# A change to a kernel

A Trainium2 kernel in Tile for eight cores. Each change is traced through the code before it is run; then its result is given, and at the end why.

## The inputs

From the reference program:

~~~python
D_MODEL = 2048
BATCH = 1
SEQ = 256
DEPTH = 2
N_MIXERS = 2
N_SSD_LAYERS = (DEPTH + 1) // 2
N_FOX_LAYERS = DEPTH // 2
EPS = 1e-6
SSD_EXPAND = 2
SSD_D_INNER = SSD_EXPAND * D_MODEL
SSD_HEAD_DIM = 64
SSD_N_HEADS = SSD_D_INNER // SSD_HEAD_DIM
SSD_N_GROUPS = 8
SSD_HEADS_PER_GROUP = SSD_N_HEADS // SSD_N_GROUPS
SSD_D_STATE = 128
SSD_CONV_K = 4
SSD_CHUNK = 128
SSD_CONV_DIM = SSD_D_INNER + 2 * SSD_N_GROUPS * SSD_D_STATE
SSD_IN_DIM = SSD_D_INNER + SSD_CONV_DIM + SSD_N_HEADS
FOX_N_HEADS = 16
FOX_HEAD_DIM = 128
FOX_WIDTH = FOX_N_HEADS * FOX_HEAD_DIM
FOX_IN_DIM = 3 * FOX_WIDTH + FOX_N_HEADS
FOX_Q_BLOCK = 128
FFN_HIDDEN = int(math.ceil(8 * D_MODEL / 3 / 256) * 256)
PLE_DIM = 256
kernel_name = "hybrid_ssd_fox_sandwich_ple"
~~~

The reference program's inputs, by name, type and shape, before any split over the cores:

~~~text
x: bfloat16 [1, 256, 2048]
p: bfloat16 [2, 1, 256, 256]
norm_mix_pre: bfloat16 [2, 2048]
norm_mix_post: bfloat16 [2, 2048]
norm_ffn_pre: bfloat16 [2, 2048]
norm_ffn_post: bfloat16 [2, 2048]
ssd_w_in: bfloat16 [1, 2048, 10304]
ssd_conv_w: bfloat16 [1, 4, 6144]
ssd_conv_b: bfloat16 [1, 6144]
ssd_dt_bias: bfloat16 [1, 64]
ssd_a_log: bfloat16 [1, 64]
ssd_d: bfloat16 [1, 64]
ssd_norm_w: bfloat16 [1, 4096]
ssd_w_out: bfloat16 [1, 4096, 2048]
fox_w_in: bfloat16 [1, 2048, 6160]
fox_b_f: bfloat16 [1, 16]
fox_w_out: bfloat16 [1, 2048, 2048]
ffn_w_gate: bfloat16 [2, 2048, 5632]
ffn_w_up: bfloat16 [2, 2048, 5632]
ffn_w_down: bfloat16 [2, 5632, 2048]
ple_w_proj: bfloat16 [2, 256, 2048]
ple_norm: bfloat16 [2, 2048]
ple_w_gate: bfloat16 [2, 2048, 2048]
~~~

## The kernel

This version passes the check below. Parts that the changes do not touch are left out, as marked.

~~~python
from concourse import mybir
import concourse.bass as bass
import concourse.tile as tile
F32 = mybir.dt.float32
BF = mybir.dt.bfloat16
ACT = mybir.ActivationFunctionType
ALU = mybir.AluOpType
MUL, ADD, SUB, MAX, MIN = ALU.mult, ALU.add, ALU.subtract, ALU.max, ALU.min
AX = mybir.AxisListType.X
GRP = [list(range(8))]
EPS = 1e-6
ALL = ("core_a", "core_b", "hbm")
D = 2048
RING = 10
def input_shard_spec():
    return {
        "ssd_dt_bias": (None, ALL),
        "ssd_a_log": (None, ALL),
        "ssd_d": (None, ALL),
        "ssd_norm_w": (None, ALL),
        "ssd_w_out": (None, ALL, None),
        "fox_b_f": (None, ALL),
# ... lines 23 to 30 left out
def kernel(tc, ins, outs):
    nc = tc.nc
    out = outs[0]
    V, S, T, P, Q = nc.vector, nc.scalar, nc.tensor, nc.gpsimd, nc.sync
    from contextlib import ExitStack
    with ExitStack() as es:
        cp = es.enter_context(tc.sbuf_pool(name="const", bufs=1))
# ... lines 38 to 41 left out
        ep = early.enter_context(tc.sbuf_pool(name="early", bufs=1))
        pp = es.enter_context(tc.psum_pool(name="ps", bufs=1))
        cur = [0]
        def mm(shape, dt=F32, name="mm"):
            return pp.tile(shape, dt, name=name, tag=f"mm{cur[0]}", bufs=2)
        def tp(shape, name="tp"):
            return pp.tile(shape, BF, name=name, tag=f"tp{cur[0]}", bufs=1)
        def sm(shape, name="sm"):
            return pp.tile(shape, F32, name=name, tag=f"sm{cur[0]}", bufs=1)
        def kt(shape, dt_, name, bufs=1):
            return kp.tile(shape, dt_, name=name, tag=f"{name}_{cur[0]}", bufs=bufs)
        land = [ap.tile([128, D], BF, name=f"land{b}") for b in range(2)]
        ag = [ap.tile([128, 8, 256], BF, name=f"ag{b}") for b in range(2)]
        ag2 = [ap.tile([128, 8, 256], BF, name=f"ag2{b}") for b in range(2)]
        h3c = [ap.tile([128, 256], F32, name=f"h3c{b}") for b in range(2)]
        hsh = [ap.tile([128, 256], F32, name=f"hsh{b}") for b in range(2)]
        pst = ap.tile([128, 8, 4], F32, name="pst")
        fss = [ap.tile([128, 8], F32, name=f"fss{b}") for b in range(2)]
# ... lines 60 to 64 left out
        def send(dst, src, **kw):
            s = cc.sems[nsem[0]]
            nsem[0] += 1
            inc = cc.remote_dma_broadcast_einops(dst, src, remote_sem=s, **kw)
            cc.wait_inc(s, inc, acquire=[dst])
        es.enter_context(tc.manual_schedule())
        pidq = Q.partition_id()
        x = ins["x"]
        xt = [kp.tile([128, D], BF, name=f"xt{b}", tag=f"part_{b}", bufs=1) for b in range(2)]
        npre = cp.tile([16, 128], BF, name="npre")
        Q.dma_start(out=npre[:], in_=ins["norm_mix_pre"][0, :].rearrange("(k p) -> k p", p=128))
        for b in range(2):
            Q.dma_start(out=xt[b][:], in_=x[0, b * 128:(b + 1) * 128, :])
        def ring(shape, name):
            return wp.tile(shape, BF, name=name, tag="ring", bufs=RING)
        win = ins["ssd_w_in"][0].rearrange("(k p) c -> p k c", p=128)
        w_dt = cp.tile([128, 16, 8], BF, name="w_dt")
        w_xbc, w_z = [], []
        def load_x(n):
            t = ring([128, 16, 256], f"w_x{n}")
            for g in range(0, 16, 8):
                ks = slice(g, g + 8)
                Q.dma_start(out=t[:, ks, :], in_=win[:, ks, bass.ds(pidq * 512 + 4096 + n * 256, 256)])
            w_xbc.append(t)
        Q.dma_start(out=w_dt[:], in_=win[:, :, bass.ds(pidq * 8 + 10240, 8)])
        load_x(0)
        cw = ep.tile([5, 768], BF, name="cw")
        cwd, cbd = ins["ssd_conv_w"], ins["ssd_conv_b"]
        for o, n, c0, st in ((0, 512, 0, 512), (512, 128, 4096, 128), (640, 128, 5120, 128)):
            Q.dma_start(out=cw[0:1, o:o + n], in_=cbd[0:1, bass.ds(pidq * st + c0, n)])
            Q.dma_start(out=cw[1:5, o:o + n], in_=cwd[0, :, bass.ds(pidq * st + c0, n)])
        def bc(src_row, n, name):
            t = cp.tile([128, n], BF, name=name)
            Q.dma_start(out=t[:], in_=src_row.partition_broadcast(128))
            return t
        dtb = bc(ins["ssd_dt_bias"][0, :], 8, "dtb")
        alog = bc(ins["ssd_a_log"][0, :], 8, "alog")
        dsk = bc(ins["ssd_d"][0, :], 8, "dsk")
        snw = cp.tile([4, 128], BF, name="snw")
        Q.dma_start(out=snw[:], in_=ins["ssd_norm_w"][0, :].rearrange("(k p) -> k p", p=128))
        t = ring([128, 16, 256], "w_bc")
        for n in range(2):
            Q.dma_start(out=t[:, :, n * 128:(n + 1) * 128], in_=win[:, :, bass.ds(pidq * 128 + 8192 + n * 1024, 128)])
        w_bc = t
        load_x(1)
        w_xbc.append(w_bc)
        for n in range(2):
            t = ring([128, 16, 256], f"w_z{n}")
            Q.dma_start(out=t[:], in_=win[:, :, bass.ds(pidq * 512 + n * 256, 256)])
            w_z.append(t)
        def rows2(src, name, spans):
            res = []
            for n in range(0, len(spans), 2):
                t = ring([128, 2, D], f"{name}{n}")
                for q in range(2):
                    r, m = spans[n + q]
                    for c in range(0, D, 1024):
                        Q.dma_start(out=t[0:m, q, c:c + 1024], in_=src[r:r + m, c:c + 1024])
                    res.append(t[0:m, q, :])
            return res
        def kpieces(name, n, cuts, load):
            res = []
            for lo, hi in zip(cuts, cuts[1:]):
                t = ring([128, hi - lo, n], f"{name}{lo}")
                load(t, lo, hi)
                res += [t[:, k, :] for k in range(hi - lo)]
            return res
        def load_gu(i):
            res = [[[None] * 16 for _ in range(2)] for _ in range(2)]
            vs = [ins[nm][i].rearrange("(k p) c -> p k c", p=128) for nm in ("ffn_w_gate", "ffn_w_up")]
            for lo in range(0, 32, 11):
                for m in range(2):
# ... lines 137 to 147 left out
        def load_dn(i):
            spans = [(n * 352 + c * 128, 96 if c == 2 else 128) for n in range(2) for c in range(3)]
            return rows2(ins["ffn_w_down"][i], f"w_dn{i}", spans)
        def load_pg(i):
            t = ring([128, 16, 256], f"w_pg{i}")
            v = ins["ple_w_gate"][i].rearrange("(k p) c -> p k c", p=128)
            for k in range(0, 16, 2):
                Q.dma_start(out=t[:, k:k + 2, :], in_=v[:, k:k + 2, :])
            return t
        w_so = rows2(ins["ssd_w_out"][0], "w_so", [(g * 128, 128) for g in range(4)])
        hf = [ap.tile([128, 256], F32, name=f"hf{b}") for b in range(2)]
        h0 = []
        for b in range(2):
            t = ap.tile([128, 256], BF, name=f"h0{b}")
            Q.dma_start(out=t[:], in_=x[0, bass.ds(pidq * 16 + b * 128, 16), :].rearrange("t (j f) -> (t j) f", f=256))
            h0.append(t)
        w8 = ep.tile([8, 6, 256], BF, name="w8")
# ... lines 165 to 170 left out
        for i in range(2):
            t = ep.tile([128, 2, 256], BF, name=f"w_pp{i}")
            Q.dma_start(out=t[:], in_=ins["ple_w_proj"][i].rearrange("(k p) c -> p k c", p=128))
            w_pp.append(t)
            t = ep.tile([128, 2, 256], BF, name=f"p_tm{i}")
            Q.dma_start(out=t[:], in_=ins["p"][i, 0].rearrange("(b p) c -> p b c", p=128))
            p_tm.append(t)
        plw = [bc(ins["ple_norm"][i, :], 256, f"plw{i}") for i in range(2)]
        mpw = bc(ins["norm_mix_pre"][1, bass.ds(pidq * 256, 256)], 256, "mpw")
        bfb = bc(ins["fox_b_f"][0, :], 2, "bfb")
        fin = ins["fox_w_in"][0].rearrange("(k p) c -> p k c", p=128)
        w_ff = cp.tile([128, 16, 2], BF, name="w_ff")
        w_gu = [load_gu(0)]
        w_dn = [load_dn(0)]
        w_pg = [load_pg(0)]
        Q.dma_start(out=w_ff[:], in_=fin[:, :, bass.ds(pidq * 2 + 6144, 2)])
        def load_fi(t, lo, hi):
            for s in (2, 0, 1):
                Q.dma_start(out=t[:, :, s * 256:(s + 1) * 256],
                            in_=fin[:, lo:hi, bass.ds(pidq * 256 + s * 2048, 256)])
        w_fi = kpieces("w_fi", 768, (0, 4, 8, 12, 16), load_fi)
        w_fo = rows2(ins["fox_w_out"][0], "w_fo", [(0, 128), (128, 128)])
        w_gu.append(load_gu(1))
        w_dn.append(load_dn(1))
        w_pg.append(load_pg(1))
        onesb = cp.tile([128, 128], BF, name="onesb")
        V.memset(onesb[:], 1.0)
        ident = cp.tile([128, 128], BF, name="ident")
        P.affine_select(out=ident[:], in_=onesb[:], pattern=[[-1, 128]], compare_op=ALU.is_equal,
                        fill=0.0, base=0, channel_multiplier=1)
        onesf = cp.tile([128, 128], F32, name="onesf")
        V.memset(onesf[:], 1.0)
        negh = cp.tile([128, 1], F32, name="negh")
        V.memset(negh[:], -0.5)
        halfrow = cp.tile([1, 256], BF, name="halfrow")
        V.memset(halfrow[:], 0.5)
        zb = cp.tile([128, 128], BF, name="zb")
        V.memset(zb[:], 0.0)
        identf = cp.tile([128, 128], F32, name="identf")
        P.affine_select(out=identf[:], in_=onesf[:], pattern=[[-1, 128]], compare_op=ALU.is_equal,
                        fill=0.0, base=0, channel_multiplier=1)
        def rstd(src, n, name, inv=1.0 / D):
            v = kt([128, n], F32, name + "v")
            V.tensor_scalar(v[:], src, inv, EPS, MUL, ADD)
            r = kt([128, n], F32, name)
            P.tensor_tensor(r[:], v[:], negh[:].broadcast_to([128, n]), ALU.pow)
            return r
        pt = tp([128, 16], "npT")
        T.transpose(pt[:], npre[:], ident[0:16, 0:16])
        npreT = cp.tile([128, 16], F32, name="npreT")
        V.tensor_copy(npreT[:], pt[:])
        xpad = ep.tile([128, 6, 260], BF, name="xpad")
        V.memset(xpad[:, :, 0:4], 0.0)
        uT = ep.tile([128, 16, 256], BF, name="uT")
        xss = ap.tile([128, 2], F32, name="xss")
        dgc = ep.tile([128, 6, 4, 128], BF, name="dgc")
        xjk = dgc[:].rearrange("p a b c -> p (a b c)")[:, 0:D]
        S.activation(xjk, xt[0][:], ACT.Square, accum_out=xss[:, 0:1])
        for b in range(2):
            bs = slice(b * 128, (b + 1) * 128)
            for g in range(2):
                cur[0] = g
                ps = tp([128, 8, 128], "xT")
                for c in range(8):
                    k = g * 8 + c
                    T.transpose(ps[:, c, :], xt[b][:, k * 128:(k + 1) * 128], ident[:])
                    if c == 4:
                        V.tensor_tensor(uT[:, g * 8:g * 8 + 5, bs], ps[:, 0:5, :],
                                        npreT[:, g * 8:g * 8 + 5].unsqueeze(2).broadcast_to([128, 5, 128]), MUL)
                    if c > 4:
                        S.activation(uT[:, k, bs], ps[:, c, :], ACT.Copy, scale=npreT[:, k:k + 1])
        S.activation(xjk, xt[1][:], ACT.Square, accum_out=xss[:, 1:2])
        rx = rstd(xss[:], 2, "rx")
        hrx = ap.tile([128, 2], F32, name="hrx")
        V.tensor_scalar(hrx[:], rx[:], 0.5, None, MUL)
        rb = ep.tile([128, 256], F32, name="rb")
        dgs = []
        for b in range(2):
            dg = ep.tile([128, 128], F32, name=f"dg{b}")
            V.tensor_scalar(dg[:], identf[:], rx[:, b:b + 1], None, MUL)
            dgs.append(dg)
        tri = cp.tile([128, 128], BF, name="tri")
        P.affine_select(out=tri[:], in_=onesb[:], pattern=[[1, 128]], compare_op=ALU.is_ge,
                        fill=0.0, base=0, channel_multiplier=-1)
        sl = cp.tile([128, 128], BF, name="sl")
        P.affine_select(out=sl[:], in_=onesb[:], pattern=[[-1, 128]], compare_op=ALU.is_ge,
                        fill=0.0, base=-1, channel_multiplier=1)
        cwT = cp.tile([128, 6, 4], F32, name="cwT")
        def conv_w():
            ps = tp([128, 6, 8], "cwp")
            for c in range(6):
                T.transpose(ps[:, c, 0:5], cw[:, c * 128:(c + 1) * 128], ident[0:5, 0:5])
            V.tensor_scalar(cwT[:], ps[:, :, 1:5], 0.5, None, MUL)
            for c in range(6):
                V.tensor_tensor(dgc[:, c, :, :], ident[:].unsqueeze(1).broadcast_to([128, 4, 128]),
                                cwT[:, c, :].unsqueeze(2).broadcast_to([128, 4, 128]), MUL)
        xc = ep.tile([128, 6, 256], BF, name="xc")
        def in_proj(c):
            ps = mm([128, 256], name="xbc")
            for k in range(16):
                T.matmul(ps[:], w_xbc[c // 2][:, k, (c % 2) * 128:(c % 2) * 128 + 128], uT[:, k, :], start=k == 0, stop=k == 15)
                if k in (3, 7, 11) and c in (2, 3):
                    yield (0.53, 0, True)
            if c == 0:
                for b in range(2):
                    pr_ = sm([128, 128], "rbp")
                    T.matmul(pr_[:], onesf[:], dgs[b][:], start=True, stop=True)
                    V.tensor_copy(rb[:, b * 128:(b + 1) * 128], pr_[:])
            V.tensor_tensor(xpad[:, c, 4:260], ps[:], rb[:], MUL)
            if c == 0:
                conv_w()
            yield (0.53, 0, True)
        def conv(c):
            pc = mm([128, 256], name="conv")
            T.matmul(pc[:], cw[0:1, c * 128:(c + 1) * 128], halfrow[:], start=True, stop=False)
            for k in range(4):
                T.matmul(pc[:], dgc[:, c, k, :], xpad[:, c, k + 1:k + 257], start=False, stop=k == 3)
            th = ep.tile([128, 256], F32, name="th", bufs=2)
            S.activation(th[:], pc[:], ACT.Tanh)
            V.scalar_tensor_tensor(xc[:, c, :], th[:], 1.0, pc[:], ADD, MUL)
        def decay_in():
            dtr = ap.tile([128, 2, 8], F32, name="dtr")
            for b in range(2):
                ps = sm([128, 8], "dtp")
                for k in range(16):
                    T.matmul(ps[:], uT[:, k, b * 128:(b + 1) * 128], w_dt[:, k, :], start=k == 0, stop=k == 15)
                V.scalar_tensor_tensor(dtr[:, b, :], ps[:], rx[:, b:b + 1], dtb[:], MUL, ADD)
            nab = kt([128, 2, 8], F32, "nab")
            V.scalar_tensor_tensor(nab[:], dtr[:], -1.0, dtr[:], MUL, MIN)
            ex = kt([128, 2, 8], F32, "ex")
            S.activation(ex[:], nab[:], ACT.Exp)
            aexp = cp.tile([128, 8], F32, name="aexp")
            S.activation(aexp[:], alog[:], ACT.Exp)
            lx = kt([128, 2, 8], F32, "lx")
            S.activation(lx[:], ex[:], ACT.Ln, bias=1.0)
            dt = ap.tile([128, 2, 8], F32, name="dt")
            V.scalar_tensor_tensor(dt[:], dtr[:], 0.0, lx[:], MAX, ADD)
            adt = ap.tile([128, 2, 8], F32, name="adt")
            adtb = ap.tile([128, 2, 8], BF, name="adtb")
            for b in range(2):
                V.scalar_tensor_tensor(adt[:, b, :], dt[:, b, :], -1.0, aexp[:], MUL, MUL)
                V.tensor_copy(adtb[:, b, :], adt[:, b, :])
            return dt, adt, adtb
        xdone, pdone = [False], [0]
        def startup():
            yield from in_proj(0)
            dts.append(decay_in())
            yield from in_proj(1)
            yield from in_proj(4)
            conv(0)
            conv(1)
            yield (1.5, 0, True)
            yield from in_proj(5)
            conv(4)
            yield (0.8, 0, True)
            cur[0] = 1
            conv(5)
            yield (0.8, 0, True)
            pdone[0] = 1
            yield from in_proj(2)
            yield from in_proj(3)
            conv(2)
            yield (0.8, 0, True)
            conv(3)
            xdone[0] = True
            yield (0.8, 0, True)
            yield from z_proj()
        dts = []
        sz = []
        def z_proj():
            for b in range(2):
                ps = mm([128, 512], name="zp")
                for n in range(2):
                    for k in range(16):
                        T.matmul(ps[:, n * 256:(n + 1) * 256], uT[:, k, b * 128:(b + 1) * 128], w_z[n][:, k, :],
                                 start=k == 0, stop=k == 15)
                        if k % 4 == 3 and not (n == 1 and k == 15):
                            yield (0.53, 0, True)
                th = ep.tile([128, 512], F32, name="thz", bufs=1)
                S.activation(th[:], ps[:], ACT.Tanh, scale=hrx[:, b:b + 1])
                z = ep.tile([128, 512], BF, name=f"sz{b}")
                V.scalar_tensor_tensor(z[:], th[:], 1.0, ps[:], ADD, MUL)
                sz.append(z)
                yield (0.53, 0, True)
        mneg = cp.tile([128, 128], BF, name="mneg")
        gm0 = ep.tile([128, 128], F32, name="gm0")
        gm = cp.tile([128, 128], F32, name="gm")
        p16r = ep.tile([128, 16, 8], BF, name="p16r")
        p16 = cp.tile([128, 16], BF, name="p16")
        sel = cp.tile([128, 8, 16, 8], BF, name="sel")
        e8 = cp.tile([8, 16, 8], BF, name="e8")
        wb = cp.tile([128, 6, 256], BF, name="wb")
        snT = cp.tile([128, 4], F32, name="snT")
        P.affine_select(out=gm0[:], in_=onesf[:], pattern=[[-8, 16], [0, 8]], compare_op=ALU.is_ge,
                        fill=0.0, base=0, channel_multiplier=1)
        P.affine_select(out=gm[:], in_=gm0[:], pattern=[[8, 16], [0, 8]], compare_op=ALU.is_ge,
                        fill=0.0, base=7, channel_multiplier=-1)
        P.affine_select(out=p16r[:], in_=onesb[:].rearrange("p (a b) -> p a b", b=8),
                        pattern=[[-1, 16], [-16, 8]], compare_op=ALU.is_equal,
                        fill=0.0, base=0, channel_multiplier=1)
        P.affine_select(out=e8[:], in_=onesb[0:8, :].rearrange("p (a b) -> p a b", b=8),
                        pattern=[[0, 16], [-1, 8]], compare_op=ALU.is_equal,
                        fill=0.0, base=0, channel_multiplier=1)
        P.affine_select(out=mneg[:], in_=zb[:], pattern=[[-1, 128]], compare_op=ALU.is_ge,
                        fill=-1e30, base=0, channel_multiplier=1)
        def late_consts():
            V.tensor_reduce(out=p16[:], in_=p16r[:], axis=AX, op=MAX)
            V.memset(sel[:], 0.0)
            yield (0, 0, False)
            for j in range(8):
                V.tensor_copy(sel[:, j, :, j], p16[:])
            for n in range(6):
                yield (0.13, 0, False)
                ps = mm([128, 256], name="wbp")
                T.matmul(ps[:], e8[:].rearrange("p a b -> p (a b)"), w8[:, n, :], start=True, stop=True)
                S.copy(wb[:, n, :], ps[:])
        evn = [0]
        def evac(dst, src, scale=None):
            evn[0] ^= 1
            if evn[0]:
                if scale is None:
                    S.copy(dst, src)
                else:
                    S.activation(dst, src, ACT.Copy, scale=scale)
            else:
                if scale is None:
                    V.tensor_copy(dst, src)
                else:
                    V.tensor_scalar(dst, src, scale, None, MUL)
        def out_proj(b, chunks, scale=None, after=None):
            part = kt([128, D], BF, "part")
            for n in range(4):
                ps = mm([128, 512], name="op")
                for i, (l, wr) in enumerate(chunks):
                    T.matmul(ps[:], l, wr[:, n * 512:(n + 1) * 512], start=i == 0, stop=i == len(chunks) - 1)
                evac(part[:, n * 512:(n + 1) * 512], ps[:], scale)
                if n < 3:
                    yield (0.26 * len(chunks), 0, False)
# ... lines 409 to 412 left out
        def post_norm(b, w_idx, h_in, h_out, nm):
            ps = mm([128, 256], name="red")
            for j in range(8):
                T.matmul(ps[:], sel[:, j, :, :].rearrange("p a b -> p (a b)"),
                         land[b][:, j * 256:(j + 1) * 256], start=j == 0, stop=j == 7)
            jk = kt([128, 256], F32, "jk")
            ss = kt([128, 1], F32, "ss")
            S.activation(jk[:], ps[:], ACT.Square, accum_out=ss[:])
            yield (1.1, 0.7, False)
            p1 = sm([128, 1], "ssp")
            T.matmul(p1[:], gm[:], ss[:], start=True, stop=True)
            r = rstd(p1[:], 1, "r1")
            t = kt([128, 256], F32, "pnt")
            V.scalar_tensor_tensor(t[:], ps[:], r[:], wb[:, w_idx, :], MUL, MUL)
            V.tensor_tensor(h_out, t[:], h_in, ADD)
            yield (0.1, 2.0, False)
        def gather_T(b, src_bf, dst):
            ps = tp([128, 2, 128], "gT")
            for f in range(2):
                T.transpose(ps[:, f, :], src_bf[:, f * 128:(f + 1) * 128], ident[:])
            m = kt([128, 128, 2], BF, "gmsg")
            V.tensor_copy(m[:].rearrange("p q f -> p f q"), ps[:])
            send(dst, m[:].rearrange("p q f -> p (q f)"), repeat="R p f -> S p R f")
        def lhs_of(t, k):
            return t[:].rearrange("p r (t k) -> p (r t) k", k=16)[:, :, k]
        def ffn(b, i, h):
            ss = kt([128, 1], F32, "ss2")
            jk = kt([128, 256], F32, "jk")
            S.activation(jk[:], h[:], ACT.Square, accum_out=ss[:])
            yield (0, 0.7, False)
            p1 = sm([128, 1], "ssp2")
            T.matmul(p1[:], gm[:], ss[:], start=True, stop=True)
            r = rstd(p1[:], 1, "rf")
            hn = kt([128, 256], BF, "hn")
            V.scalar_tensor_tensor(hn[:], h[:], r[:], wb[:, i * 3 + 1, :], MUL, MUL)
            yield (0.1, 1.5, False)
            gather_T(b, hn, ag[b][:])
            yield (0.1, 2.8, True)
            while lp[0] is None:
                yield (0, 0.2, True)
            wg, wu = w_gu[i]
            chunks = []
            pend = None
            def finish(n, a):
                pt = tp([128, 3, 128], "aT")
                for c in range(3):
                    m = 96 if c == 2 else 128
                    T.transpose(pt[0:m, c, :], a[:, c * 128:c * 128 + m], ident[:])
                aT = lt([128, 3, 128], BF, "aT", bufs=2)
                S.mul(aT[:, 0:2, :], pt[:, 0:2, :], 0.5)
                V.tensor_scalar(aT[0:96, 2, :], pt[0:96, 2, :], 0.5, None, MUL)
                for c in range(3):
                    m = 96 if c == 2 else 128
                    chunks.append((aT[0:m, c, :], w_dn[i][n * 3 + c]))
            for n in range(2):
                pg = mm([128, 352], name="pg")
                for k in range(16):
                    T.matmul(pg[:], lhs_of(ag[b], k), wg[n][k], start=k == 0, stop=k == 15)
                    if k % 4 == 3 and k < 15:
                        yield (0.72, 0, True)
                th = lt([128, 352], F32, "thg")
                S.activation(th[:], pg[:], ACT.Tanh, scale=0.5)
                s1 = lt([128, 352], F32, "s1")
                V.scalar_tensor_tensor(s1[:], th[:], 1.0, pg[:], ADD, MUL)
                yield (0.72, 0, True)
                pu = mm([128, 352], name="pu")
                for k in range(16):
                    T.matmul(pu[:], lhs_of(ag[b], k), wu[n][k], start=k == 0, stop=k == 15)
                    if k % 4 == 3 and k < 15:
                        if n == 1 and k == 3:
                            finish(0, pend)
                        yield (0.72, 0, True)
                a = lt([128, 352], BF, "a")
                V.tensor_tensor(a[:], s1[:], pu[:], MUL)
                pend = a
                yield (0.72, 0 if n == 0 else 0.5, n == 0)
            finish(1, pend)
            yield (0.2, 0.5, False)
            yield from out_proj(b, chunks)
        lp = [None]
        def lt(shape, dt_, name, bufs=1):
            return lp[0].tile(shape, dt_, name=name, tag=f"{name}_{cur[0]}", bufs=bufs)
        left = [3]
        def early_done():
            left[0] -= 1
            if left[0] == 0:
                early.close()
                lp[0] = es.enter_context(tc.sbuf_pool(name="late", bufs=1, reuse_waits="tile"))
        raws = {}
        pe_ok = [False]
        def ple_prep():
            while not (xdone[0] and len(sz) == 2):
                yield (0, 0.5, True)
            st = ap.tile([128, 4], F32, name="pst_l")
            for i in range(2):
                pT = ep.tile([128, 2, 256], BF, name="pT", tag="pT", bufs=2)
                for k in range(2):
                    pt = tp([128, 256], "pT_")
                    for b in range(2):
                        T.transpose(pt[:, b * 128:(b + 1) * 128], p_tm[i][:, b, k * 128:(k + 1) * 128], ident[:])
                    S.copy(pT[:, k, :], pt[:])
                    yield (0.2, 0.5, True)
                for b in range(2):
                    ps = sm([128, 256], "pep")
                    for k in range(2):
                        T.matmul(ps[:], pT[:, k, b * 128:(b + 1) * 128], w_pp[i][:, k, :], start=k == 0, stop=k == 1)
                    rw = ap.tile([128, 256], F32, name=f"per{i}{b}")
                    V.tensor_copy(rw[:], ps[:])
                    jk = kp.tile([128, 256], F32, name="jkp", tag="jkp", bufs=1)
                    n = i * 2 + b
                    S.activation(jk[:], rw[:], ACT.Square, accum_out=st[:, n:n + 1])
                    raws[n] = rw
                    yield (0.26, 0.5, True)
            early_done()
            send(pst[:], st[:], repeat="R p f -> S p R f")
            yield (0, 4, False)
            tot = ap.tile([128, 4], F32, name="ptot")
            V.tensor_reduce(out=tot[:], in_=pst[:].rearrange("p r f -> p f r"), axis=AX, op=ADD)
            r = rstd(tot[:], 4, "rpe")
            yield (0, 2, False)
            pe_ok[0] = True
            for n in range(4):
                V.scalar_tensor_tensor(raws[n][:], raws[n][:], r[:, n:n + 1], plw[n // 2][:], MUL, MUL)
            yield (0, 1, True)
        def ple(b, i, h):
# ... lines 538 to 550 left out
            V.scalar_tensor_tensor(t[:], th[:], 1.0, raws[i * 2 + b][:], ADD, MUL)
            return t
        st_bf = ep.tile([128, 512], BF, name="st_bf")
        def ekt(shape, dt_, name):
            return ep.tile(shape, dt_, name=name, tag=f"{name}_{cur[0]}", bufs=1)
        def ekt1(shape, dt_, name):
            return ep.tile(shape, dt_, name=name, tag=name, bufs=1)
        Ms, eds = [], []
        def ssd_pre():
            while not pdone[0]:
                yield (0, 0.3, False)
            dt, adt, adtb = dts[0]
            pt = tp([128, 4], "snT")
            T.transpose(pt[:], snw[:], ident[0:4, 0:4])
            V.tensor_copy(snT[:], pt[:])
            yield (0.1, 1.0, False)
            for b in range(2):
                bs = slice(b * 128, (b + 1) * 128)
                lh = ekt1([128, 8, 128], BF, "lh")
                for r in range(2):
                    rs_ = slice(r * 4, r * 4 + 4)
                    V.tensor_tensor(lh[:, rs_, :], sl[:].unsqueeze(1).broadcast_to([128, 4, 128]),
                                    adt[:, b, rs_].unsqueeze(2).broadcast_to([128, 4, 128]), MUL)
                ps = sm([128, 128], "cb")
                T.matmul(ps[:], xc[:, 4, bs], xc[:, 5, bs], start=True, stop=True)
                cbm = ekt1([128, 128], BF, "cbm")
                V.tensor_tensor(cbm[:], ps[:], tri[:], MUL)
                yield (0.1, 1.2, False)
                L = ekt1([128, 8, 128], BF, "L")
                for g in range(2):
                    ps = mm([128, 4, 128], name="seg")
                    for r in range(4):
                        T.matmul(ps[:, r, :], lh[:, g * 4 + r, :], tri[:], start=True, stop=True)
                    S.activation(L[:, g * 4:g * 4 + 4, :], ps[:], ACT.Exp)
                ps = sm([128, 8], "dec")
                T.matmul(ps[:], sl[:] if b == 0 else tri[:], adtb[:, b, :], start=True, stop=True)
                ed = ep.tile([128, 8], F32, name=f"ed{b}")
                S.activation(ed[:], ps[:], ACT.Exp)
                if b == 0:
                    pb = tp([128, 128], "btm")
                    T.transpose(pb[:], xc[:, 4, bs], ident[:])
                    S.copy(bt[:], pb[:])
                yield (0.6, 1.0, False)
                M = ep.tile([128, 8, 128], BF, name=f"M{b}")
                for g in range(2):
                    gs = slice(g * 4, g * 4 + 4)
                    V.tensor_tensor(M[:, gs, :], L[:, gs, :], cbm[:].unsqueeze(1).broadcast_to([128, 4, 128]), MUL)
                yield (0, 0.5, False)
                Ms.append(M)
                eds.append(ed)
        bt = ep.tile([128, 128], BF, name="bt")
        st_ok = [False]
        def ssd(b):
            bs = slice(b * 128, (b + 1) * 128)
            while len(Ms) <= b or not xdone[0] or len(sz) < b + b:
                yield (0, 0.2, False)
            dt, adt, adtb = dts[0]
            M, ed = Ms[b], eds[b]
            px = tp([128, 512], "xtm")
            for c in range(4):
                T.transpose(px[:, c * 128:(c + 1) * 128], xc[:, c, bs], ident[:])
            px3 = px[:].rearrange("p (r d) -> p r d", r=8)
            xd = ekt([128, 8, 64], BF, "xd")
            V.tensor_tensor(xd[:], px3, dsk[:].unsqueeze(2).broadcast_to([128, 8, 64]), MUL)
            xdt = ekt([128, 8, 64], BF, "xdt")
            V.tensor_tensor(xdt[:], px3, dt[:, b, :].unsqueeze(2).broadcast_to([128, 8, 64]), MUL)
            if b == 0:
                xds = ep.tile([128, 8, 64], BF, name="xds", tag="yo")
                V.tensor_tensor(xds[:], xdt[:], ed[:].unsqueeze(2).broadcast_to([128, 8, 64]), MUL)
            yield (0.3, 0.8, False)
            py = mm([128, 512], name="py")
            T.matmul(py[:], ident[:], xd[:].rearrange("p r d -> p (r d)"), start=True, stop=False)
            if b == 1:
                while not st_ok[0]:
                    yield (0, 0.2, False)
                po = mm([128, 512], name="po")
                T.matmul(po[:], xc[:, 5, bs], st_bf[:], start=True, stop=True)
                yo = ekt1([128, 8, 64], BF, "yo")
                V.tensor_tensor(yo[:], po[:].rearrange("p (r d) -> p r d", r=8),
                                ed[:].unsqueeze(2).broadcast_to([128, 8, 64]), MUL)
            yield (0.5, 0.6, False)
            for r in range(8):
                T.matmul(py[:, r * 64:(r + 1) * 64], M[:, r, :], xdt[:, r, :], start=False, stop=False,
                         skip_group_check=True)
            if b == 1:
                T.matmul(py[:], ident[:], yo[:].rearrange("p r d -> p (r d)"), start=False, stop=True)
            else:
                T.matmul(py[:], zb[:], xd[:].rearrange("p r d -> p (r d)"), start=False, stop=True)
                pst_ = mm([128, 512], name="stp")
                T.matmul(pst_[:], bt[:], xds[:].rearrange("p r d -> p (r d)"), start=True, stop=True)
                S.copy(st_bf[:], pst_[:])
                st_ok[0] = True
            yield (0.6, 0, False)
            while len(sz) <= b:
                yield (0, 0.2, False)
            yz = ekt([128, 512], BF, "yz")
            V.scalar_tensor_tensor(yz[:], py[:], hrx[:, b:b + 1], sz[b][:], MUL, MUL)
            yield (0, 0.9, False)
            pt = tp([128, 4, 128], "yT")
            for c in range(4):
                T.transpose(pt[:, c, :], yz[:, c * 128:(c + 1) * 128], ident[:])
            yT = ekt([128, 4, 128], BF, "yT")
            for c in range(2):
                c2 = slice(c * 2, c * 2 + 2)
                V.tensor_tensor(yT[:, c2, :], pt[:, c2, :], snT[:, c2].unsqueeze(2).broadcast_to([128, 2, 128]), MUL)
            ss = kt([128, 1], F32, "ssg")
            jk = ep.tile([128, 512], BF, name="jkg", tag="lh")
            S.activation(jk[:], yz[:], ACT.Square, accum_out=ss[:])
            rg = rstd(ss[:], 1, "rg", 1.0 / 512)
            yield (0.3, 0.5, False)
            yield from out_proj(b, [(yT[:, c, :], w_so[c]) for c in range(4)], rg[:], early_done)
        kT = ap.tile([128, 2, 2, 128], BF, name="kT")
        vt = ap.tile([128, 2, 256], BF, name="vt")
        lfs = ap.tile([128, 2, 2, 128], BF, name="lfs")
        def fox(b):
            tot = kt([128, 1], F32, "ftot")
            V.tensor_reduce(out=tot[:], in_=fss[b][:], axis=AX, op=ADD)
            r = rstd(tot[:], 1, "rfx")
            rq = kt([128, 1], F32, "rq")
            V.tensor_scalar(rq[:], r[:], 128.0 ** -0.5, None, MUL)
            p1 = mm([128, 512], name="qk")
            p2 = mm([128, 258], name="vf")
            for k in range(16):
                lt_ = ag[b][:, k // 2, (k % 2) * 128:(k % 2) * 128 + 128]
# ... lines 675 to 739 left out
            yield (0.4 * nb, 2.3, False)
            pt = tp([128, 2, nb, 128], "prT")
            for h in range(2):
                for kb in range(nb):
                    T.transpose(pt[:, h, kb, :], prb[:, h, kb, :], ident[:])
            prT = lt([128, 2, nb, 128], BF, "prT")
            V.tensor_copy(prT[:], pt[:])
            yield (0.2, 0.6, False)
            po = mm([128, 2, 128], name="oT")
            for h in range(2):
                for kb in range(nb):
# ... lines 751 to 754 left out
            yield (0.2, 0.6, False)
            yield from out_proj(b, [(oT[:, h, :], w_fo[h]) for h in range(2)])
        foxed = [False]
        def net(b):
            yield from ssd(b)
            if b == 0:
                yield from late_consts()
            yield from post_norm(b, 0, h0[b][:], hf[b][:], "r0")
            yield from ffn(b, 0, hf[b])
            yield from post_norm(b, 2, hf[b][:], hf[b][:], "r1")
            t = yield from ple(b, 0, hf[b])
            h = kt([128, 256], F32, "h4")
            V.scalar_tensor_tensor(h[:], t[:], 0.5, h3c[b][:], MUL, ADD)
            m = kt([128, 256], BF, "m4")
            jk = kt([128, 256], F32, "jk")
            ss = kt([128, 1], F32, "ss4")
            hw = kt([128, 256], BF, "hn")
            V.tensor_tensor(hw[:], h[:], mpw[:], MUL)
            S.activation(jk[:], h[:], ACT.Square, accum_out=ss[:])
            yield (2.1, 1.6, False)
            ps = tp([128, 256], "h4T")
            for f in range(2):
                T.transpose(ps[:, f * 128:(f + 1) * 128], hw[:, f * 128:(f + 1) * 128], ident[:])
            S.copy(m[:], ps[:])
            send(ag[b][:], m[:], repeat="R p f -> S p R f")
            send(fss[b][:].unsqueeze(2), ss[:], repeat="R p f -> S p R f")
            send(hsh[b][:], h[:], rearrange="R (S t) f -> S (t R) f", sizes={"t": 16})
            yield (0.1, 2.9, True)
            while b == 1 and not foxed[0]:
                yield (0, 0.2, True)
            yield from fox(b)
            foxed[0] = True
            yield from post_norm(b, 3, hsh[b][:], hf[b][:], "r2")
            yield from ffn(b, 1, hf[b])
            yield from post_norm(b, 5, hf[b][:], hf[b][:], "r3")
            t = yield from ple(b, 1, hf[b])
            m = kt([128, 256], BF, "hn")
            V.scalar_tensor_tensor(m[:], t[:], 0.5, h3c[b][:], MUL, ADD)
            send(ag[b][:], m[:], repeat="R p f -> S p R f")
            Q.dma_start(out=out[0, b * 128:(b + 1) * 128, :].rearrange("p (r f) -> p r f", r=8), in_=ag[b][:])
            yield (2.1, 0, False)
        def setup():
            yield from ple_prep()
        def run(gens):
            live = [[g, b, 0.0, False] for g, b in gens]
            T_ = 0.0
            while live:
                ready = [e for e in live if e[2] <= T_ + 1e-9]
                if not ready:
                    T_ = min(e[2] for e in live)
                    continue
                e = next((e for e in ready if not e[3]), ready[0])
                cur[0] = e[1]
                try:
                    c, lat, bulk = next(e[0])
                except StopIteration:
                    live.remove(e)
                    continue
                T_ += c
                e[2], e[3] = T_ + lat, bulk
        run([(startup(), 1), (ssd_pre(), 0), (net(0), 0), (net(1), 1), (setup(), 1)])
~~~

## The check

Each version is built for the chip and then run in the instruction-level simulator with its race detector on. The run must end, and the outputs must be finite and agree with the reference within bounds. A version can fail by a data race, a semaphore race, a deadlock, NaN or inf, wrong values, a read of memory that it has not written, or a refusal by the build. The simulator fills memory that was never written with NaN and refuses most reads of bytes that still belong to an earlier tile. Tile gives a tile its slot at its first write; tiles of one tag take their slots in the order in which the code first writes them, while other ready work may be reordered; a deadlock over slots is found when the kernel is built.

## Change 1, to the kernel above

~~~diff
--- before.py
+++ after.py
@@ -82,36 +82,29 @@
         w_xbc, w_z = [], []
         def load_x(n):
             t = ring([128, 16, 256], f"w_x{n}")
-            for g in range(0, 16, 8):
-                ks = slice(g, g + 8)
-                Q.dma_start(out=t[:, ks, :], in_=win[:, ks, bass.ds(pidq * 512 + 4096 + n * 256, 256)])
+            Q.dma_start(out=t[:], in_=win[:, :, bass.ds(pidq * 512 + 4096 + n * 256, 256)])
             w_xbc.append(t)
-        Q.dma_start(out=w_dt[:], in_=win[:, :, bass.ds(pidq * 8 + 10240, 8)])
         load_x(0)
-        cw = ep.tile([5, 768], BF, name="cw")
-        cwd, cbd = ins["ssd_conv_w"], ins["ssd_conv_b"]
-        for o, n, c0, st in ((0, 512, 0, 512), (512, 128, 4096, 128), (640, 128, 5120, 128)):
-            Q.dma_start(out=cw[0:1, o:o + n], in_=cbd[0:1, bass.ds(pidq * st + c0, n)])
-            Q.dma_start(out=cw[1:5, o:o + n], in_=cwd[0, :, bass.ds(pidq * st + c0, n)])
-        def bc(src_row, n, name):
-            t = cp.tile([128, n], BF, name=name)
-            Q.dma_start(out=t[:], in_=src_row.partition_broadcast(128))
-            return t
-        dtb = bc(ins["ssd_dt_bias"][0, :], 8, "dtb")
-        alog = bc(ins["ssd_a_log"][0, :], 8, "alog")
-        dsk = bc(ins["ssd_d"][0, :], 8, "dsk")
-        snw = cp.tile([4, 128], BF, name="snw")
-        Q.dma_start(out=snw[:], in_=ins["ssd_norm_w"][0, :].rearrange("(k p) -> k p", p=128))
         t = ring([128, 16, 256], "w_bc")
         for n in range(2):
             Q.dma_start(out=t[:, :, n * 128:(n + 1) * 128], in_=win[:, :, bass.ds(pidq * 128 + 8192 + n * 1024, 128)])
-        w_bc = t
+        Q.dma_start(out=w_dt[:], in_=win[:, :, bass.ds(pidq * 8 + 10240, 8)])
         load_x(1)
-        w_xbc.append(w_bc)
+        w_xbc.append(t)
         for n in range(2):
             t = ring([128, 16, 256], f"w_z{n}")
             Q.dma_start(out=t[:], in_=win[:, :, bass.ds(pidq * 512 + n * 256, 256)])
             w_z.append(t)
+        pids = S.partition_id()
+        cw = ep.tile([5, 768], BF, name="cw")
+        cwd, cbd = ins["ssd_conv_w"], ins["ssd_conv_b"]
+        for o, n, c0, st in ((0, 512, 0, 512), (512, 128, 4096, 128), (640, 128, 5120, 128)):
+            S.dma_start(out=cw[0:1, o:o + n], in_=cbd[0:1, bass.ds(pids * st + c0, n)])
+            S.dma_start(out=cw[1:5, o:o + n], in_=cwd[0, :, bass.ds(pids * st + c0, n)])
+        def bc(src_row, n, name, eng=Q):
+            t = cp.tile([128, n], BF, name=name)
+            eng.dma_start(out=t[:], in_=src_row.partition_broadcast(128))
+            return t
         def rows2(src, name, spans):
             res = []
             for n in range(0, len(spans), 2):
@@ -198,6 +191,11 @@
         ident = cp.tile([128, 128], BF, name="ident")
         P.affine_select(out=ident[:], in_=onesb[:], pattern=[[-1, 128]], compare_op=ALU.is_equal,
                         fill=0.0, base=0, channel_multiplier=1)
+        dtb = bc(ins["ssd_dt_bias"][0, :], 8, "dtb", P)
+        alog = bc(ins["ssd_a_log"][0, :], 8, "alog", P)
+        dsk = bc(ins["ssd_d"][0, :], 8, "dsk", P)
+        snw = cp.tile([4, 128], BF, name="snw")
+        P.dma_start(out=snw[:], in_=ins["ssd_norm_w"][0, :].rearrange("(k p) -> k p", p=128))
         onesf = cp.tile([128, 128], F32, name="onesf")
         V.memset(onesf[:], 1.0)
         negh = cp.tile([128, 1], F32, name="negh")
@@ -215,6 +213,10 @@
             r = kt([128, n], F32, name)
             P.tensor_tensor(r[:], v[:], negh[:].broadcast_to([128, n]), ALU.pow)
             return r
+        for n in range(9):
+            wps = mm([128, 512], name="warm")
+            for c in range(4):
+                T.matmul(wps[:, c * 128:(c + 1) * 128], onesb[:], onesb[:], start=True, stop=True)
         pt = tp([128, 16], "npT")
         T.transpose(pt[:], npre[:], ident[0:16, 0:16])
         npreT = cp.tile([128, 16], F32, name="npreT")
@@ -234,11 +236,11 @@
                 for c in range(8):
                     k = g * 8 + c
                     T.transpose(ps[:, c, :], xt[b][:, k * 128:(k + 1) * 128], ident[:])
-                    if c == 4:
-                        V.tensor_tensor(uT[:, g * 8:g * 8 + 5, bs], ps[:, 0:5, :],
-                                        npreT[:, g * 8:g * 8 + 5].unsqueeze(2).broadcast_to([128, 5, 128]), MUL)
-                    if c > 4:
-                        S.activation(uT[:, k, bs], ps[:, c, :], ACT.Copy, scale=npreT[:, k:k + 1])
+                V.tensor_tensor(uT[:, g * 8:g * 8 + 5, bs], ps[:, 0:5, :],
+                                npreT[:, g * 8:g * 8 + 5].unsqueeze(2).broadcast_to([128, 5, 128]), MUL)
+                for c in range(5, 8):
+                    k = g * 8 + c
+                    S.activation(uT[:, k, bs], ps[:, c, :], ACT.Copy, scale=npreT[:, k:k + 1])
         S.activation(xjk, xt[1][:], ACT.Square, accum_out=xss[:, 1:2])
         rx = rstd(xss[:], 2, "rx")
         hrx = ap.tile([128, 2], F32, name="hrx")
@@ -255,7 +257,7 @@
         sl = cp.tile([128, 128], BF, name="sl")
         P.affine_select(out=sl[:], in_=onesb[:], pattern=[[-1, 128]], compare_op=ALU.is_ge,
                         fill=0.0, base=-1, channel_multiplier=1)
-        cwT = cp.tile([128, 6, 4], F32, name="cwT")
+        cwT = cp.tile([128, 6, 4], BF, name="cwT")
         def conv_w():
             ps = tp([128, 6, 8], "cwp")
             for c in range(6):
@@ -272,13 +274,11 @@
                 if k in (3, 7, 11) and c in (2, 3):
                     yield (0.53, 0, True)
             if c == 0:
+                pr_ = sm([128, 256], "rbp")
                 for b in range(2):
-                    pr_ = sm([128, 128], "rbp")
-                    T.matmul(pr_[:], onesf[:], dgs[b][:], start=True, stop=True)
-                    V.tensor_copy(rb[:, b * 128:(b + 1) * 128], pr_[:])
+                    T.matmul(pr_[:, b * 128:(b + 1) * 128], onesf[:], dgs[b][:], start=True, stop=True)
+                S.copy(rb[:], pr_[:])
             V.tensor_tensor(xpad[:, c, 4:260], ps[:], rb[:], MUL)
-            if c == 0:
-                conv_w()
             yield (0.53, 0, True)
         def conv(c):
             pc = mm([128, 256], name="conv")
@@ -290,11 +290,12 @@
             V.scalar_tensor_tensor(xc[:, c, :], th[:], 1.0, pc[:], ADD, MUL)
         def decay_in():
             dtr = ap.tile([128, 2, 8], F32, name="dtr")
+            pd = sm([128, 2, 8], "dtp")
             for b in range(2):
-                ps = sm([128, 8], "dtp")
                 for k in range(16):
-                    T.matmul(ps[:], uT[:, k, b * 128:(b + 1) * 128], w_dt[:, k, :], start=k == 0, stop=k == 15)
-                V.scalar_tensor_tensor(dtr[:, b, :], ps[:], rx[:, b:b + 1], dtb[:], MUL, ADD)
+                    T.matmul(pd[:, b, :], uT[:, k, b * 128:(b + 1) * 128], w_dt[:, k, :], start=k == 0, stop=k == 15)
+            for b in range(2):
+                V.scalar_tensor_tensor(dtr[:, b, :], pd[:, b, :], rx[:, b:b + 1], dtb[:], MUL, ADD)
             nab = kt([128, 2, 8], F32, "nab")
             V.scalar_tensor_tensor(nab[:], dtr[:], -1.0, dtr[:], MUL, MIN)
             ex = kt([128, 2, 8], F32, "ex")
@@ -311,12 +312,20 @@
                 V.scalar_tensor_tensor(adt[:, b, :], dt[:, b, :], -1.0, aexp[:], MUL, MUL)
                 V.tensor_copy(adtb[:, b, :], adt[:, b, :])
             return dt, adt, adtb
+        dfe = ep.tile([128, 4], BF, name="dfe")
+        dD = ep.tile([128, 4, 128], BF, name="dD")
         xdone, pdone = [False], [0]
         def startup():
             yield from in_proj(0)
+            yield from in_proj(1)
+            conv_w()
+            yield from in_proj(4)
             dts.append(decay_in())
-            yield from in_proj(1)
-            yield from in_proj(4)
+            for hp in range(2):
+                hs = slice(hp * 64, hp * 64 + 64)
+                V.tensor_copy(dfe[hs, :], dsk[hs, :].rearrange("p (c h) -> p c h", h=2)[:, :, hp])
+            V.tensor_tensor(dD[:], ident[:].unsqueeze(1).broadcast_to([128, 4, 128]),
+                            dfe[:].unsqueeze(2).broadcast_to([128, 4, 128]), MUL)
             conv(0)
             conv(1)
             yield (1.5, 0, True)
@@ -334,6 +343,7 @@
             conv(3)
             xdone[0] = True
             yield (0.8, 0, True)
+            sel_consts()
             yield from z_proj()
         dts = []
         sz = []
@@ -373,17 +383,20 @@
                         fill=0.0, base=0, channel_multiplier=1)
         P.affine_select(out=mneg[:], in_=zb[:], pattern=[[-1, 128]], compare_op=ALU.is_ge,
                         fill=-1e30, base=0, channel_multiplier=1)
-        def late_consts():
+        P.memset(sel[:], 0.0)
+        wb_ok = [False]
+        def sel_consts():
             V.tensor_reduce(out=p16[:], in_=p16r[:], axis=AX, op=MAX)
-            V.memset(sel[:], 0.0)
-            yield (0, 0, False)
             for j in range(8):
                 V.tensor_copy(sel[:, j, :, j], p16[:])
+        def late_consts():
+            yield (0, 0, True)
             for n in range(6):
-                yield (0.13, 0, False)
-                ps = mm([128, 256], name="wbp")
+                ps = sm([128, 256], name="wbp")
                 T.matmul(ps[:], e8[:].rearrange("p a b -> p (a b)"), w8[:, n, :], start=True, stop=True)
                 S.copy(wb[:, n, :], ps[:])
+                yield (0.13, 0.5, True)
+            wb_ok[0] = True
         evn = [0]
         def evac(dst, src, scale=None):
             evn[0] ^= 1
@@ -503,6 +516,7 @@
         def ple_prep():
             while not (xdone[0] and len(sz) == 2):
                 yield (0, 0.5, True)
+            yield from late_consts()
             st = ap.tile([128, 4], F32, name="pst_l")
             for i in range(2):
                 pT = ep.tile([128, 2, 256], BF, name="pT", tag="pT", bufs=2)
@@ -570,7 +584,7 @@
                 for r in range(2):
                     rs_ = slice(r * 4, r * 4 + 4)
                     V.tensor_tensor(lh[:, rs_, :], sl[:].unsqueeze(1).broadcast_to([128, 4, 128]),
-                                    adt[:, b, rs_].unsqueeze(2).broadcast_to([128, 4, 128]), MUL)
+                                    adtb[:, b, rs_].unsqueeze(2).broadcast_to([128, 4, 128]), MUL)
                 ps = sm([128, 128], "cb")
                 T.matmul(ps[:], xc[:, 4, bs], xc[:, 5, bs], start=True, stop=True)
                 cbm = ekt1([128, 128], BF, "cbm")
@@ -610,16 +624,13 @@
             for c in range(4):
                 T.transpose(px[:, c * 128:(c + 1) * 128], xc[:, c, bs], ident[:])
             px3 = px[:].rearrange("p (r d) -> p r d", r=8)
-            xd = ekt([128, 8, 64], BF, "xd")
-            V.tensor_tensor(xd[:], px3, dsk[:].unsqueeze(2).broadcast_to([128, 8, 64]), MUL)
             xdt = ekt([128, 8, 64], BF, "xdt")
             V.tensor_tensor(xdt[:], px3, dt[:, b, :].unsqueeze(2).broadcast_to([128, 8, 64]), MUL)
             if b == 0:
                 xds = ep.tile([128, 8, 64], BF, name="xds", tag="yo")
                 V.tensor_tensor(xds[:], xdt[:], ed[:].unsqueeze(2).broadcast_to([128, 8, 64]), MUL)
-            yield (0.3, 0.8, False)
+            yield (0.3, 1.0, False)
             py = mm([128, 512], name="py")
-            T.matmul(py[:], ident[:], xd[:].rearrange("p r d -> p (r d)"), start=True, stop=False)
             if b == 1:
                 while not st_ok[0]:
                     yield (0, 0.2, False)
@@ -628,14 +639,14 @@
                 yo = ekt1([128, 8, 64], BF, "yo")
                 V.tensor_tensor(yo[:], po[:].rearrange("p (r d) -> p r d", r=8),
                                 ed[:].unsqueeze(2).broadcast_to([128, 8, 64]), MUL)
-            yield (0.5, 0.6, False)
+                yield (0.3, 0.7, False)
             for r in range(8):
-                T.matmul(py[:, r * 64:(r + 1) * 64], M[:, r, :], xdt[:, r, :], start=False, stop=False,
-                         skip_group_check=True)
-            if b == 1:
-                T.matmul(py[:], ident[:], yo[:].rearrange("p r d -> p (r d)"), start=False, stop=True)
-            else:
-                T.matmul(py[:], zb[:], xd[:].rearrange("p r d -> p (r d)"), start=False, stop=True)
+                o, hp = py[:, r * 64:(r + 1) * 64], slice(r % 2 * 64, r % 2 * 64 + 64)
+                T.matmul(o, xc[hp, r // 2, bs], dD[hp, r // 2, hp], start=True, stop=False)
+                if b == 1:
+                    T.matmul(o, ident[:], yo[:, r, :], start=False, stop=False)
+                T.matmul(o, M[:, r, :], xdt[:, r, :], start=False, stop=True)
+            if b == 0:
                 pst_ = mm([128, 512], name="stp")
                 T.matmul(pst_[:], bt[:], xds[:].rearrange("p r d -> p (r d)"), start=True, stop=True)
                 S.copy(st_bf[:], pst_[:])
@@ -650,9 +661,9 @@
             for c in range(4):
                 T.transpose(pt[:, c, :], yz[:, c * 128:(c + 1) * 128], ident[:])
             yT = ekt([128, 4, 128], BF, "yT")
-            for c in range(2):
-                c2 = slice(c * 2, c * 2 + 2)
-                V.tensor_tensor(yT[:, c2, :], pt[:, c2, :], snT[:, c2].unsqueeze(2).broadcast_to([128, 2, 128]), MUL)
+            V.tensor_tensor(yT[:, 0:2, :], pt[:, 0:2, :], snT[:, 0:2].unsqueeze(2).broadcast_to([128, 2, 128]), MUL)
+            for c in range(2, 4):
+                S.activation(yT[:, c, :], pt[:, c, :], ACT.Copy, scale=snT[:, c:c + 1])
             ss = kt([128, 1], F32, "ssg")
             jk = ep.tile([128, 512], BF, name="jkg", tag="lh")
             S.activation(jk[:], yz[:], ACT.Square, accum_out=ss[:])
@@ -757,8 +768,8 @@
         foxed = [False]
         def net(b):
             yield from ssd(b)
-            if b == 0:
-                yield from late_consts()
+            while not wb_ok[0]:
+                yield (0, 0.2, False)
             yield from post_norm(b, 0, h0[b][:], hf[b][:], "r0")
             yield from ffn(b, 0, hf[b])
             yield from post_norm(b, 2, hf[b][:], hf[b][:], "r1")
~~~

### Trace

1. Hunks in order.
- `load_x` becomes one DMA; ring order is w_x0, w_bc, w_x1; `w_dt` loads later.
- `cw` loads move to S with `pids`; `bc` gains `eng`; dtb, alog, dsk and snw load from P after `ident`.
- Nine `warm` tiles are added on tag mm0.
- The uT evacuation moves behind all eight transposes.
- `cwT` becomes BF. `pr_` is one [128, 256] sm tile, copied by S. `conv_w` moves behind `in_proj(1)`.
- `decay_in` uses one `pd` tile [128, 2, 8] and runs after `in_proj(4)`; `dfe` and `dD` are new in `ep`.
- `sel` is zeroed by P; `sel_consts` runs in startup; `late_consts` runs in `ple_prep` on sm1, with flag `wb_ok`.
- `lh` uses `adtb`. `xd` goes; the D-skip becomes K=64 matmuls; the py groups become per head.
- Half of yT moves to S.

2. Does `w_xbc` still hold x0, x1, bc? The `t` inside `load_x` is local, so after `load_x(1)` the outer `t` is still the w_bc tile. `w_xbc.append(t)` makes index 2 w_bc, and `in_proj(4)` and `in_proj(5)` read index 2. Ring slots are first written in the order x0, bc, x1, as before. The merged DMA gives 16 runs on each of 128 partitions, far under 65,535 descriptors per engine.

3. Who writes the moved small tensors? `cw` has six S DMAs covering row 0 and rows 1:5 over columns 0:512, 512:640 and 640:768, which is all of [5, 768]. The offset comes from `S.partition_id()`, S's own register. dtb, alog, dsk and snw keep their names and are issued on P before `decay_in`, `ssd_pre` and the `dfe` copies. They are plain copies, and the Trainium skill's DMA page allows these from ACT and POOL queues. None waits on a later instruction of its queue.

4. Can the warm tiles jam mm0? Each is 2 KiB, one bank, with four start/stop matmuls on `onesb`, which V.memset has filled. They have no reader, so each is released when its own matmuls finish; tile 3 reuses a slot that only PE wrote. Trip 9 ends with nothing held.

5. xT: `ps` is 8 × 128 × 2 = 2048 bytes, one bank. Each slice is transposed before V reads 0:5 and S reads 5, 6, 7. V and S reading one bank at once would collide, but Tile orders different engines on one bank, so no concurrent pair remains.

6. Does `conv_w` come in time? `dgc` is first scratch for the two Square activations through `xjk`, a view of the same tile. `conv_w` is issued in startup after both, and tracked write order separates them. Its first reader, `conv(0)`, follows `in_proj(4)` and `decay_in`. `cwT` in BF holds a bf16 weight times 0.5, exact apart from underflow.

7. `pr_`: b=0 fills columns 0:128 and closes; b=1's start clears bits across the bank but not data, and nothing accumulates on the first half afterwards. `pd` is the same: 16 matmuls for b=0 end with stop before b=1 starts. V reads both halves after the last matmul. `ssd_pre` waits on `pdone`, set after `dts.append`, so the later `decay_in` is still ahead of it.

8. `dfe` and `dD`. For hp=0, partitions 0:64 receive dsk columns 0, 2, 4, 6; for hp=1, partitions 64:128 receive 1, 3, 5, 7. So dfe[p, c] is D of head 2c + hp, all 128 partitions written. `dD` is that diagonal, every element written. Head r takes `xc[hp, r // 2, bs]` as lhsT [64, 128] and `dD[hp, r // 2, hp]` as rhs [64, 64], both from partition 0 or 64. r=0 gives channel d times D0; r=3 gives block 1, partitions 64:128, D3; r=7 gives block 3, D7. Channel r·64+d sits in block r//2 at partition (r%2)·64+d, so the result matches the removed `xd` term with one rounding fewer.

9. Do the per-head groups damage each other in the py bank? For r=0, start clears the bank's bits and writes columns 0:64; M accumulates with stop. For r=1, start clears all bits, yet columns 0:64 are finished. At r=7 all eight are complete. For b=1 the `yo` matmul sits between start and stop of the same columns. The removed ident and zb matmuls leave no column unwritten: 8 × 64 = 512.

10. Row tiles: the Trainium skill's PSUM page warns that writes from different row tiles of one mode into one bank×quadrant collide. Is that met? The sequence is K=64 at row 0, K=128 `M`, K=64 at row 64, K=128 `M`. Between two different 64-row tiles there is always a full-array matmul that uses both halves' rows, and matmuls start and complete in program order. No two half tiles are neighbours in this loop.

11. PSUM slots in `ssd`. For b=1, `po` is now first written before `py`. Tag mm1 has two slots; `z_proj` is finished by then because `len(sz) < 2` blocks, and the new `late_consts` uses sm, not mm. `po` takes one, `py` the other, and `yo` frees `po`. For b=0, `py` and `pst_` take the two mm0 slots; `S.copy(st_bf...)` frees one. If `seg` tiles of `ssd_pre` arrive while py is open, the freed slot serves them in turn, their reader being an S.activation in the same stretch. No cycle forms.

12. Can `wb_ok` starve? Nets poll with (0, 0.2, False), so they are not ready again until time moves, and bulk generators then run. `ple_prep` needs `xdone` and two `sz`, both from startup, which waits on no net. `late_consts` then fills wb 0 to 5, each sm1 tile copied before its yield, and sets the flag.

13. Do the early tiles outlive their pool? `w8` is read in `late_consts`, before `ple_prep` calls `early_done`. `p16r` is read in `sel_consts`, before `z_proj`, hence before `sz` is full. `dD` is last read in each `ssd`, before `out_proj` receives `early_done` (its body is partly left out). Space: dD adds 1024 bytes and dfe a few; two `xd` tags of 1024 bytes go. The pool shrinks.

14. `sel` is zeroed by P in SBUF, legal, and V's eight copies are ordered after it. Columns outside the j slice stay zero. `lh` from `adtb` is unchanged in value: `sl` is 0 or 1 and `lh` was rounded to bf16 anyway.

15. yT: V writes 0:2, S writes 2 and 3 with `snT[:, c:c + 1]`, an F32 [128, 1] scale. `snT` is written in `ssd_pre` before any `M`, and `ssd` waits for `Ms`. The four chunks are covered.

16. Nothing followed to a failure. The riskiest new access is the partition-64 matmul into the shared py bank; `T.matmul(o, M[:, r, :], xdt[:, r, :], start=False, stop=True)` closes both its group and its row-tile adjacency. The `send` plumbing is partly unseen and gives no ground for a fault. The forecast is a pass.

Verdict before the run: it passes the check (chance of passing: 82 in 100).

### Result

The version failed with a data race.

~~~text
concourse.bass_interp.WorkerRaceCondition: Worker process crashed during simulation: 1 (exit code 1), 2 (exit code 1), 3 (exit code 1), 4 (exit code 1), 5 (exit code 1), 6 (exit code 1), 7 (exit code 1), 8 (exit code 1)
Worker 1 raised bass_rust.PsumBankConflict: PSUM bank conflict (core 0): PE WRITE(py_836) and the earlier PE WRITE(py_836) both use PSUM bank 1, partitions 0-31, and nothing orders them: the earlier instruction is PE instruction #530 and engine PE is only synchronized with PE instructions through #518. PSUM collision: two Tensor Engine matmuls from different row tiles (stationary operands at SBUF partitions 0 and 64, tiling mode 64x128) write the same PSUM bank quadrant (partitions 0-127 and 0-127) without ordering. The PE array runs different row tiles of one tiling mode concurrently; on trn2 [cut]
Prior Instruction I-837 :  PE Matmult wait:S[Activation_88]>=29 out=[dt.float32@py_836_set:[[512, 128], [1, 64]]] in=[dt.bfloat16@dD_498_set:[[512, 64], [1, 64]], dt.bfloat16@xc_496_set:[[1536, 64], [1, 128]]] start_tensor_calc=True stop_tensor_calc=False tile_size=(64, 128) tile_position=(0, 0) ldweights=False  layer=timed_kernel
Current Instruction I-839 :  PE Matmult out=[dt.float32@py_836_set+64:[[512, 128], [1, 64]]] in=[dt.bfloat16@dD_498_set+32832:[[512, 64], [1, 64]], dt.bfloat16@xc_496_set+98304:[[1536, 64], [1, 128]]] start_tensor_calc=True stop_tensor_calc=False tile_size=(64, 128) tile_position=(64, 0) ldweights=False  layer=timed_kernel
Prior Instruction Traceback:
File "kernel.py", line 826, in kernel
run([(startup(), 1), (ssd_pre(), 0), (net(0), 0), (net(1), 1), (setup(), 1)])
File "kernel.py", line 820, in run
c, lat, bulk = next(e[0])
File "kernel.py", line 770, in net
yield from ssd(b)
~~~

## Trying a fix

The message reports two PE writes to `py_836`, bank 1, from row tiles at partitions 0 and 64, with PE synchronized only through #518 while the earlier write is #530. Current I-839 reads `dD` at +32832 = 64·512 + 64 and `xc` at +98304 = 64·1536: head 1, b = 0. Prior I-837 starts both at 0: head 0. Only I-838, the `M` matmul, stands between them; step 10 took that and program order as enough, but Tile adds nothing beyond queue order. The text is cut after "on trn2". The line that set it off is `T.matmul(o, xc[hp, r // 2, bs], dD[hp, r // 2, hp], ...)`. A repair must remove the half-array tiles. `dD` is diagonal, so all 128 rows over columns `hp` add only zeros. That one line serves every head and both b; no other printed matmul starts its operands at partition 64.

~~~diff
--- before.py
+++ after.py
@@ -643,5 +643,5 @@
             for r in range(8):
                 o, hp = py[:, r * 64:(r + 1) * 64], slice(r % 2 * 64, r % 2 * 64 + 64)
-                T.matmul(o, xc[hp, r // 2, bs], dD[hp, r // 2, hp], start=True, stop=False)
+                T.matmul(o, xc[:, r // 2, bs], dD[:, r // 2, hp], start=True, stop=False)
                 if b == 1:
                     T.matmul(o, ident[:], yo[:, r, :], start=False, stop=False)
~~~

Every matmul into `py` now contracts over 128 partitions, so no two row tiles meet in its bank. The 64 added rows of `dD` are written zeros and `xc` is fully written and finite, so the sums stay. No tile, slot or byte is added. Each head still closes before the next start clears the bits. The remaining risk is a fault hidden behind this one, in the moved loads, the smaller waits or left-out lines. Chance of passing: 88 in 100.

The patched version passed the check.

The pass confirms that, with full-height operands for the skip term, the check no longer finds a pair of row tiles in the bank of `py`, and that it finds no second fault behind the first. The patched version was not run on a chip. The patch cures the fault: the half-array tiles are gone, while the diagonal `dD`, the removal of `xd` and the per-head groups stay. It gives up only the K=64 form of the skip matmuls. The statement before the run that a repair must remove the half-array tiles was too strict: by the rule, outputs of the two row tiles in different PSUM banks, or a wait that orders their writes, would also keep them apart; neither was tried.

## Why change 1 failed

The rule that decides the case is in the Trainium skill's PSUM page: different row tiles may not access one PSUM bank at the same time, and software must order them. Before the change, the skip term was formed on V as `xd` and added by `T.matmul(py[:], ident[:], xd[:].rearrange("p r d -> p (r d)"), start=True, stop=False)`. That matmul and all the others into `py` contracted over 128 partitions, so no second row tile existed.

For the chip, that page measures error 1004 for such writes at four or more columns; here there are 64. Whether a full-array matmul between them separates them on the chip was not run, so harm there is unclear.

The trace in hindsight. Step 10 went wrong. It raised the right warning and named the right pair of row tiles, then closed it with "Between two different 64-row tiles there is always a full-array matmul that uses both halves' rows, and matmuls start and complete in program order." Nothing cited supports treating a full-array matmul as an order between row tiles. Completing in program order does not keep two writes from being in flight together: the Trainium skill's TensorE page shows packed tiles starting about 4 ns apart and still finishing in order. The PSUM page leaves the ordering to software.

The printed code showed `hp` changing with `r % 2`, one `py` for all eight heads, and, between r=0 and r=1 of b=0, only an `M` matmul whose inputs `M` and `xdt` do not depend on the r=0 write, so no wait there can order that write. That was enough to leave the suspicion open. For b=1 the loop adds the `yo` matmul between the halves, which step 10 left out; it is PE work too, and the `yo` it reads does not depend on the first half's write, so it adds no order.

Step 16 then repeated "row-tile adjacency" as the closing argument. Step 9's bit arithmetic holds but concerns a different hazard, and step 8's reading of `dD` as a fully written diagonal is what lets the patched version use all 128 rows.

To carry over. When a change slices a matmul's contraction so that calls use different row tiles, such as operands at partitions 0 and 64, check that the outputs go to different PSUM banks, or at least to different 32-partition quadrants, or that something beyond PE queue order separates them; a full-array matmul in between did not satisfy this detector.
